# A change to a kernel

A Trainium2 kernel in Tile. Each change is traced through the code before it is run; then its result is given, and at the end why.

## The inputs

From the reference program:

~~~python
D_MODEL = 1024
BATCH = 1
SEQ = 1024
DEPTH = 1
D_RNN = 1024
N_LRU_BLOCKS = 16
LRU_BLOCK = D_RNN // N_LRU_BLOCKS
CONV_WIDTH = 4
LRU_C = 8.0
ATTN_GROUPS = ((128, 1), (512, 4), (2048, 16))
N_GROUPS = len(ATTN_GROUPS)
HEADS_PER_GROUP = 4
HEAD_DIM = 128
ATTN_WIDTH = N_GROUPS * HEADS_PER_GROUP * HEAD_DIM
ATTN_OUT_WIDTH = HEADS_PER_GROUP * HEAD_DIM
ROPE_DIM = HEAD_DIM // 4
ROPE_THETA = 500000.0
Q_BLOCK = 128
N_BRANCHES = 2
D_FF = ((8 * D_MODEL // 3 + 255) // 256) * 256
IN_WIDTH = 2 * D_RNN + 3 * ATTN_WIDTH + N_BRANCHES * D_MODEL
EPS = 1e-6
NEG = -1e30
kernel_name = "hawk_dilated_attn_hybrid_block"
_drawn_inputs = setup_inputs
def setup_inputs(seed: int = 0) -> dict:
    key = jax.random.key(seed)
    ks = jax.random.split(key, 24)
    f32 = jnp.float32
    def nrm(k, shape, fan_in):
        return jax.random.normal(k, shape, f32) * (fan_in ** -0.5)
    def gain(k):
        return 1.0 + 0.02 * jax.random.normal(k, (DEPTH, D_MODEL), f32)
    x = jax.random.normal(ks[0], (BATCH, SEQ, D_MODEL), f32)
    offset = jax.random.randint(ks[1], (BATCH, 1), 0, 4096, dtype=jnp.int32)
    positions = offset + jnp.arange(SEQ, dtype=jnp.int32)[None, :]
    u = jax.random.uniform(ks[2], (DEPTH, D_RNN), f32, 0.9, 0.999)
    a_base = u ** (1.0 / LRU_C)
    lru_lambda = jnp.log(a_base) - jnp.log1p(-a_base)
    return {
        "x": x,
        "positions": positions,
        "pre_mix_norm": gain(ks[3]),
        "w_in": nrm(ks[4], (DEPTH, D_MODEL, IN_WIDTH), D_MODEL),
        "conv_w": nrm(ks[5], (DEPTH, CONV_WIDTH, D_RNN), CONV_WIDTH),
        "conv_b": 0.01 * jax.random.normal(ks[6], (DEPTH, D_RNN), f32),
        "w_rg": nrm(ks[7], (DEPTH, N_LRU_BLOCKS, LRU_BLOCK, LRU_BLOCK), LRU_BLOCK),
        "b_rg": 0.01 * jax.random.normal(ks[8], (DEPTH, D_RNN), f32),
        "w_ig": nrm(ks[9], (DEPTH, N_LRU_BLOCKS, LRU_BLOCK, LRU_BLOCK), LRU_BLOCK),
        "b_ig": 0.01 * jax.random.normal(ks[10], (DEPTH, D_RNN), f32),
        "lru_lambda": lru_lambda,
        "w_lru_proj": nrm(ks[11], (DEPTH, D_RNN, D_MODEL), D_RNN),
        "w_attn_proj": nrm(ks[12], (DEPTH, ATTN_OUT_WIDTH, D_MODEL), ATTN_OUT_WIDTH),
        "w_out": nrm(ks[13], (DEPTH, D_MODEL, D_MODEL), D_MODEL),
        "post_mix_norm": gain(ks[14]),
        "pre_ffn_norm": gain(ks[15]),
        "w_ffn_gate": nrm(ks[16], (DEPTH, D_MODEL, D_FF), D_MODEL),
        "w_ffn_up": nrm(ks[17], (DEPTH, D_MODEL, D_FF), D_MODEL),
        "w_ffn_down": nrm(ks[18], (DEPTH, D_FF, D_MODEL), D_FF),
        "post_ffn_norm": gain(ks[19]),
    }
def setup_inputs(seed=0):
    import zlib
    import numpy as np
    out = dict(_drawn_inputs(seed))
    spreads = {}
    factors = {'b_rg': 8.0,
     'b_ig': 8.0,
     'post_mix_norm': 3.489,
     'pre_ffn_norm': 3.426,
     'post_ffn_norm': 4.918}
    for name, (base, spread) in spreads.items():
        noise = np.random.default_rng([zlib.crc32(name.encode()), seed]).standard_normal(out[name].shape)
        drawn = base * np.exp(spread * noise) if base else spread * noise
        out[name] = __import__('jax').numpy.asarray(drawn.astype(out[name].dtype))
    for name, factor in factors.items():
        out[name] = (out[name] * factor).astype(out[name].dtype)
    return out
~~~

## The kernel

This version passes the check below. Parts that the changes do not touch are left out, as marked.

~~~python
import math
from contextlib import ExitStack, contextmanager
import concourse.bass as bass
import concourse.tile as tile
from concourse import mybir
from concourse._compat import with_exitstack
F32 = mybir.dt.float32
F32R = mybir.dt.float32r
I32 = mybir.dt.int32
AF = mybir.ActivationFunctionType
OP = mybir.AluOpType
PSUM = bass.MemoryType.PSUM
DRAM = bass.MemoryType.DRAM
S = 1024
D = 1024
KT = D // 128
NT = S // 128
NH = 4
NG = 3
DFF = 2816
NF = DFF // 128
EPS = 1e-6
NEG = -1e30
LRU_C = 8.0
QSCALE = 128 ** -0.5
WARM = 16
PRE = 4
# ... lines 28 to 30 left out
HB = (0, 1, 10, 19)
STEPS = tuple((s.split()[0], int(s.split()[1])) for s in "s0 0,e0 2,s1 2,e1 3,st 3,s2 3,e2 5,w2 6,mg 5,w1 6,v0 7,m0 8,a0 8,a1 8,w0 10,a2 11,a3 12,a4 14,a5 14".split(","))
STEPS0 = tuple((s.split()[0], int(s.split()[1])) for s in "s0 -3,e0 -3,s1 -2,e1 -2,st 0,s2 -1,e2 -1,mg 1,w2 1,w1 1,m0 4,w0 5,v0 -1,a0 4,a1 4,a2 5,a3 8,a4 8,a5 8".split(","))
EP0 = 178
EARLYA = ((188, (-3,)),)
EARLYW = ((185, 0), (189, 1))
UT = 2
EARLYP = {6: (0,), 7: (1,)}
ORDER = [(s[0], int(s[1])) for s in "t6 h1 p2 p3 x5 h0 t7 x6 x4 h2 x7 h3".split()]
# ... lines 40 to 43 left out
V_CB, V_BR, V_BI, V_LAM, V_CW, V_GP, V_END = 0, 8, 16, 24, 32, 64, 72
C_ID, C_M, C_M2, C_INV, C_SGN, C_END = 0, 128, 384, 512, 513, 514
def two_pi_parts():
    import numpy as np
    c1 = np.floor(2 * np.pi * 2 ** 9) / 2 ** 9
    c2 = np.floor((2 * np.pi - c1) * 2 ** 22) / 2 ** 22
    c3 = 2 * np.pi - c1 - c2
    return float(c1), float(c2), float(c3)
@with_exitstack
def block(ctx, tc, a, out):
    nc = tc.nc
    V, A, G, T = nc.vector, nc.scalar, nc.gpsimd, nc.tensor
    const = ctx.enter_context(tc.tile_pool(name="const", bufs=1))
    sm = ctx.enter_context(tc.tile_pool(name="sm", bufs=2))
    wctx = ExitStack()
    wp = wctx.enter_context(tc.tile_pool(name="wp", bufs=3, reuse_waits="tile"))
    vctx = ExitStack()
    vp = vctx.enter_context(tc.tile_pool(name="vp", bufs=2, reuse_waits="tile"))
    xctx = ExitStack()
    xf = xctx.enter_context(tc.tile_pool(name="xf", bufs=1, reuse_waits="tile"))
    rctx = ExitStack()
    w0p = rctx.enter_context(tc.tile_pool(name="w0p", bufs=2, reuse_waits="tile"))
    sctx = ExitStack()
    sp = sctx.enter_context(tc.tile_pool(name="sp", bufs=1, reuse_waits="tile"))
    bp = None
    hctx = ExitStack()
    hp = hctx.enter_context(tc.tile_pool(name="hp", bufs=4, side="right", reuse_waits="tile"))
    pp = ctx.enter_context(tc.tile_pool(name="pp", bufs=8, space=PSUM))
    dp = ctx.enter_context(tc.tile_pool(name="dp", bufs=1, space=DRAM))
    def b4(name, dt=F32, shape=(128, 1024)):
        return bp.tile(list(shape), dt, name=name, tag="b4")
    def ps(name="ps"):
        return pp.tile([128, 512], F32, name=name, tag="ps")
    def f(t):
        return t.bitcast(F32)
    def split(src, hi, lo, he=None, le=None):
        if he is G:
            G.tensor_scalar(hi, src, 1.0, 0.0, op0=OP.mult, op1=OP.add)
        else:
            A.activation(hi, src, AF.Copy)
        (le or V).tensor_sub(lo, src, f(hi))
    last_ld = [None]
    def load(dst, src):
        if last_ld[0] is None:
            last_ld[0] = nc.sync.dma_start(dst, src)
        else:
            with tc.issue_after(last_ld[0].ins):
                last_ld[0] = nc.sync.dma_start(dst, src)
    def wraw(name="wraw", shape=(128, 1024)):
        return wp.tile(list(shape), F32, name=name, tag="wraw", bufs=2)
    def load_split(src, hi, lo, he=None, le=None, raw=None):
        raw = raw or wraw()
        load(raw, src)
        split(raw, hi, lo, he, le)
    def wunit(src, n=1024, he=None, le=None, raw=None):
        hi = wp.tile([128, n], F32R, name="whi", tag="whi")
        lo = wp.tile([128, n], F32R, name="wlo", tag="wlo")
        load_split(src, hi, lo, he, le, raw and raw("wr"))
        return hi, lo
    def h_tiles(name):
        ts = [hp.tile([128, 4, 1024], F32R, name=f"{name}{u}", tag="h16") for u in range(2)]
        return ts, [ts[k // 4][:, k % 4, :] for k in range(KT)]
    def mm3(o, terms, first=True, last=True):
        n = len(terms)
        for i, (lh, ll, rh, rl) in enumerate(terms):
            T.matmul(o, lh, rh, start=(first and i == 0), stop=False)
            T.matmul(o, lh, rl, start=False, stop=False)
            T.matmul(o, ll, rh, start=False, stop=(last and i == n - 1))
    def gain_bc(ap, name, eng=None, mk=None):
        t = (mk or b4)(name)
        (eng.dma_start if eng else load)(t, bass.AP(tensor=ap.tensor, offset=ap.offset, ap=[[0, 128], [1, D]]))
        return t
    warm = sm.tile([128, 1], F32, name="warm", bufs=1)
    V.memset(warm, 1.0)
    A.activation(warm, warm, AF.Sqrt)
    epsc = sp.tile([128, 1], F32, name="epsc")
    V.memset(epsc, EPS)
    gneg, gpos = (sp.tile([128, 8], F32, name=n) for n in ("gneg", "gpos"))
    wz = sp.tile([128, 640], F32R, name="wz")
    V.memset(f(wz), 0.0)
    ones = sp.tile([128, 128], F32, name="ones")
    V.memset(ones, 1.0)
    pw = ps("pw")
    def keep_warm(n):
        for i in range(n):
            T.matmul(pw, wz[:, 0:128], wz[:, 128:640], start=True, stop=True)
    keep_warm(WARM)
    A.dma_start(gpos, a["vecs"][:, V_GP:V_END])
    cst = const.tile([128, C_END], F32, name="cst")
    A.dma_start(cst, a["consts"])
    vec = const.tile([128, V_GP], F32, name="vec")
# ... lines 135 to 138 left out
    def vcol(base, i):
        return vec[:, base + i:base + i + 1]
    last_act = [None]
    last_dve = [None]
    last_rb = [None]
    def rstd_of(ss):
        v = sm.tile([128, 1], F32, name="rv", bufs=4)
        V.tensor_scalar(v, ss, 1.0 / D, EPS, op0=OP.mult, op1=OP.add)
        s = sm.tile([128, 1], F32, name="rs", bufs=4)
        last_act[0] = A.activation(s, v, AF.Sqrt)
        r = sm.tile([128, 1], F32, name="rr", bufs=4)
        V.reciprocal(r, s)
        q = sm.tile([128, 1], F32, name="rq", bufs=4)
        V.scalar_tensor_tensor(q, r, v, r, op0=OP.mult, op1=OP.mult)
        V.tensor_scalar(q, q, -0.5, 1.5, op0=OP.mult, op1=OP.add)
        o = sm.tile([128, 1], F32, name="ro", bufs=4)
        last_dve[0] = V.tensor_mul(o, r, q)
        return o
    def norm_rows(src, gain, xn=None):
        if xn is None:
            xn = b4("xn")
        ss = sm.tile([128, 1], F32, name="ss", bufs=4)
        A.activation(xn, src, AF.Square, accum_out=ss)
        V.scalar_tensor_tensor(xn, src, rstd_of(ss), gain, op0=OP.mult, op1=OP.mult)
        return xn
    def nat(t, g):
        if g == 0:
            return t
        if g == 1:
            return t.rearrange("p (n i r) -> p n r i", n=2, r=4)
        return t.rearrange("p (m j) -> p j m", j=8)
    def srt(t, g):
        if g == 0:
            return t
        if g == 1:
            return t.rearrange("p (n r i) -> p n r i", n=2, r=4)
        return t.rearrange("p (j m) -> p j m", j=8)
    def half_in(p, g):
        if g == 0:
            return p
        if g == 1:
            return p.rearrange("p (i r) -> p r i", r=4)
        return p.rearrange("p (m j) -> p j m", j=8)
    def half_out(t, g, u):
        if g < 2:
            v = t[:, 512 * u:512 * u + 512]
            return v if g == 0 else v.rearrange("p (r i) -> p r i", r=4)
        return t.rearrange("p (j m) -> p j m", j=8)[:, :, 64 * u:64 * u + 64]
    def w_terms(w, k_, xh, xl, u, base=0):
        wh, wl = w
        c = slice(512 * u, 512 * u + 512)
        return [(wh[:, base + 128 * k:base + 128 * k + 128], wl[:, base + 128 * k:base + 128 * k + 128],
                 xh[k][:, c], xl[k][:, c]) for k in range(k_)]
    class Quad:
        pool = up = X = None
        P1B, W4 = 2, 1
        NAMES = dict(P1="b11", P2="b21", P6="t2", P7="t3", P5="t1", P3="b22", P4="t4")
        w = None
        def __init__(self, src, out, start=None, done=None):
            self.src, self.out, self.start, self.done = src, out, start, done
        def unit(self, src, names):
            hi = wp.tile([128, 1024], F32R, name="whi", tag="whi")
            lo = wp.tile([128, 1024], F32R, name="wlo", tag="wlo")
            split(src, hi, lo)
            for s, n in enumerate(names):
                c = slice(512 * s, 512 * s + 512)
                self.w[n] = hi[:, c], lo[:, c]
        def raw(self, s, name=None):
            if name:
                raw = Quad.pool.tile([128, 1024], F32, name=name)
            else:
                raw = wp.tile([128, 1024], F32, name="wraw", tag="wraw", bufs=2)
            load(raw, self.src[s])
            return raw
        def pre(self, name=None):
            self.w = {}
            self.unit(self.raw(0, name), ("P1", "P2"))
        def prep(self, first=None):
            r0, r1 = self.raw(0), self.raw(1)
            lo_, hi_ = slice(0, 512), slice(512, 1024)
            sa = Quad.pool.tile([128, 1024], F32, name="sa")
            sb = Quad.pool.tile([128, 1024], F32, name="sb")
            E = first or G
            E.tensor_add(sb[:, lo_], r1[:, lo_], r1[:, hi_])
            E.tensor_sub(sa[:, lo_], sb[:, lo_], r0[:, lo_])
            E.tensor_sub(sa[:, hi_], r0[:, lo_], r1[:, lo_])
            E.tensor_sub(sb[:, hi_], r0[:, hi_], sa[:, lo_])
            if self.w is None:
                self.w = {}
                self.unit(r0, ("P1", "P2"))
            self.unit(sa, ("P6", "P7"))
            self.unit(sb, ("P5", "P3"))
            h4 = Quad.pool.tile([128, 512], F32R, name="w4h", bufs=Quad.W4)
            l4 = Quad.pool.tile([128, 512], F32R, name="w4l")
            split(r1[:, hi_], h4, l4)
            self.w["P4"] = h4, l4
        def mm(self, p):
            bank = ps("pq")
            wh, wl = self.w[p]
            xh, xl = Quad.X[self.NAMES[p]]
            mm3(bank, [(wh[:, 128 * k:128 * k + 128], wl[:, 128 * k:128 * k + 128],
                        xh[:, k, :], xl[:, k, :]) for k in range(4)])
            return bank
        def start_mm(self):
            self.b = self.mm("P1"), self.mm("P2")
        def keep(self):
            self.p1 = Quad.pool.tile([128, 512], F32, name="p1", bufs=Quad.P1B)
            A.activation(self.p1, self.b[0], AF.Copy)
        def head(self):
            self.start_mm()
            self.keep()
        def first(self):
            if self.start:
                self.start()
            self.out(0, 0, self.b[1], self.p1)
        def body(self):
            def plus(bank, x):
                y = Quad.up.tile([128, 512], F32, name="uw", bufs=3)
                V.tensor_add(y, bank, x)
                return y
            u2 = plus(self.mm("P6"), self.p1)
            yield
            w = plus(self.mm("P5"), u2)
            yield
            self.out(0, 1, self.mm("P3"), w)
            yield
            bank = self.mm("P7")
            self.out(1, 1, bank, w)
            v = plus(bank, u2)
            yield
            self.out(1, 0, self.mm("P4"), v)
            if self.done:
                self.done()
            yield
    def run_quads(quads, pre, tick=None, first=None):
        quads[0].prep(first)
        for j in range(pre):
            quads[j].first()
        for j, q in enumerate(quads):
            if j + 1 < len(quads):
                quads[j + 1].prep()
            for _ in q.body():
                if tick:
                    tick()
            if pre <= j + 1 < len(quads):
                quads[j + 1].head()
                if tick:
                    tick()
                quads[j + 1].first()
                if tick:
                    tick()
    rtd = dp.tile([NG, 2, 16, S], F32, name="rtd")
    lv = const.tile([128, 6, 8], F32, name="lv")
    y, e, s_, s2, ac, c8 = (lv[:, i, :] for i in range(6))
    nc8 = e
    def decay_rates():
        lam = vec[:, V_LAM:V_LAM + 8]
        V.scalar_tensor_tensor(e, lam, -1.0, lam, op0=OP.mult, op1=OP.min)
        A.activation(e, e, AF.Exp)
        V.tensor_scalar(y, lam, -1.0, 0.0, op0=OP.mult, op1=OP.max)
        V.tensor_scalar(s2, e, 2.0, None, op0=OP.add)
        V.reciprocal(s_, s2)
        V.tensor_mul(s_, s_, e)
        V.tensor_mul(s2, s_, s_)
        V.tensor_scalar(ac, s2, 1.0 / 17, None, op0=OP.mult)
        for d in (15, 13, 11, 9, 7, 5, 3):
            V.scalar_tensor_tensor(ac, ac, 1.0 / d, s2, op0=OP.add, op1=OP.mult)
        V.scalar_tensor_tensor(ac, ac, 1.0, s_, op0=OP.add, op1=OP.mult)
        V.scalar_tensor_tensor(c8, ac, 2.0, y, op0=OP.mult, op1=OP.add)
        V.tensor_scalar(c8, c8, LRU_C, None, op0=OP.mult)
        V.tensor_scalar(nc8, c8, -1.0, None, op0=OP.mult)
    VT = {}
    vd = dp.tile([2, NG, S, 256], F32, name="vd")
    def v_block(pr, g, u):
        if g == 0:
            return vd[pr, g, 512 * u:512 * u + 512].rearrange("(p t) n -> p t n", t=4)
        if g == 1:
            return vd[pr, g, 512 * u:512 * u + 512].rearrange("(i r) n -> i r n", r=4)
        return vd[pr, g].rearrange("(i r) n -> i r n", r=8)[:, 4 * u:4 * u + 4]
    hth, hTh = h_tiles("hth")
    htl, hTl = h_tiles("htl")
    LO, HI = slice(0, 512), slice(512, 1024)
    def xq(name, shape=(128, 1024)):
        return xf.tile(list(shape), F32, name=name, tag="x", bufs=10)
    X = [xq("x", (128, 2, 512)) for _ in range(10)]
    xt = dict(zip(((0, 0), (0, 1), (1, 2), (1, 3), (2, 0), (2, 1), (1, 0), (1, 1), (0, 2), (0, 3)), X))
    x2 = [xt[2, j] for j in range(2)]
    def pair(ts, j, h):
        return ts[j // 2][:, 2 * (j % 2):2 * (j % 2) + 2, 512 * h:512 * h + 512]
    def x_load(h, j):
        load(xt[h, j], a["xT"][256 * j:256 * j + 256, 512 * h:512 * h + 512].rearrange("(k p) n -> p k n", p=128))
    W0, R0, XN = [], [], []
    def w0_load(j):
        R0.append(wraw() if j < 2 else w0p.tile([128, 1024], F32, name="w0r", tag="w0r"))
        load(R0[j], a["w_v0"][j])
    def w0_split(j):
        if j < 3:
            hi = wp.tile([128, 1024], F32R, name="whi", tag="whi")
            lo = wp.tile([128, 1024], F32R, name="wlo", tag="wlo")
        else:
            hi = sp.tile([128, 1024], F32R, name="w0h")
            lo = sp.tile([128, 1024], F32R, name="w0l")
        for k, c in enumerate((LO, HI)):
            gk = gpos[:, 2 * j + k:2 * j + k + 1]
            G.tensor_scalar(hi[:, c], R0[j][:, c], gk, 1.0, op0=OP.mult, op1=OP.mult)
            last_dve[0] = V.scalar_tensor_tensor(lo[:, c], R0[j][:, c], gk, f(hi[:, c]), op0=OP.mult, op1=OP.subtract)
        W0.append([t.rearrange("p (k n) -> p k n", n=512) for t in (hi, lo)])
    def put(h, j):
        hi = pair(hth, j, h)
        last_act[0] = A.activation(hi, xt[h, j], AF.Copy)
        last_dve[0] = V.tensor_sub(pair(htl, j, h), xt[h, j], f(hi))
    def row_load(t):
        XN.append(sp.tile([128, 1024], F32, name="xn", bufs=4))
        load(XN[t], a["x"][128 * t:128 * t + 128, :])
    def squares(t, ss):
        sq = sp.tile([128, 1024], F32, name="sq")
        last_act[0] = A.activation(sq, XN[t], AF.Square, accum_out=ss[:, t % 4:t % 4 + 1])
    def rates(ss):
        s = sp.tile([128, 4], F32, name="rs4", bufs=2)
        last_act[0] = A.activation(s, ss, AF.Sqrt, bias=epsc, scale=1.0 / D)
        r = sp.tile([128, 4], F32, name="rr4", bufs=2)
        V.reciprocal(r, s)
        e = sp.tile([128, 4], F32, name="re4", bufs=2)
        V.scalar_tensor_tensor(e, ss, D * EPS, r, op0=OP.add, op1=OP.mult)
        V.scalar_tensor_tensor(e, e, 1.0 / D, r, op0=OP.mult, op1=OP.mult)
        V.scalar_tensor_tensor(e, e, -3.0, r, op0=OP.add, op1=OP.mult)
        V.tensor_scalar(r, e, -0.5, None, op0=OP.mult)
        dg = sp.tile([128, 4, 128], F32, name="dg")
        for t in range(4):
            last_dve[0] = V.tensor_scalar(dg[:, t], ident, e[:, t:t + 1], None, op0=OP.mult)
        rb = ps("prb")
        last_rb[0] = T.matmul(rb, ones, dg.rearrange("p t n -> p (t n)"), start=True, stop=True)
        return r, rb
    def normed(h, j, rb):
        for k in range(2):
            x = xt[h, j][:, k]
            V.scalar_tensor_tensor(x, x, gneg[:, 2 * j + k:2 * j + k + 1], rb, op0=OP.mult, op1=OP.mult)
    def v0_mm(bk, h, j):
        def mm(k, t, i):
            c = slice(512 * h + 128 * t, 512 * h + 128 * t + 128)
            x, w = ((hTh, 0), (hTh, 1), (hTl, 0))[i]
            T.matmul(bk[t], x[k][:, c], W0[j][w][:, k % 2], start=(k == 0 and i == 0), stop=(k == KT - 1 and i == 2))
        if j == 0 and h == 0:
            for i in range(3):
                for k in range(2):
                    for t in range(4):
                        mm(k, t, i)
        else:
            for k in range(2 * j, 2 * j + 2):
                for t in range(4):
                    for i in range(3):
                        mm(k, t, i)
    def v0_out(bk, h, r):
        vs = sp.tile([128, 4, 512], F32, name="vs0")
        for t in range(4):
            A.activation(vs[:, t, :], bk[t], AF.Copy, scale=r[:, t:t + 1])
        for pr in range(2):
            G.dma_start(v_block(pr, 0, h), vs[:, :, 256 * pr:256 * pr + 256])
    def x_diff(n):
        for j in range(2):
            b11, b12, b21, b22 = (xt[h, 2 * u + j] for u in range(2) for h in range(2))
            o, p, q = dict(t1=(b11, b12, b11), t2=(x2[j], b22, b11), t4=(b21, b21, x2[j]), t3=(b12, b22, b12))[n]
            last_dve[0] = V.tensor_sub(o, p, q)
    for j in range(4):
        x_load(0, j)
        w0_load(j)
    for t in range(4):
        row_load(t)
    for j in range(2):
        x_load(1, j)
    for t in range(4, NT):
        row_load(t)
    for j in range(2, 4):
        x_load(1, j)
    V.tensor_scalar(gneg, gpos, -0.5, None, op0=OP.mult)
    bk0 = [ps("pv") for _ in range(4)]
    ss = [sp.tile([128, 4], F32, name=f"ss{h}") for h in range(2)]
    for j in range(4):
        if j == 0:
            w0_split(j)
            with tc.issue_after(last_dve[0].ins):
                put(0, j)
        else:
            with tc.issue_after(last_dve[0].ins):
                put(0, j)
                w0_split(j)
        if j < 3:
            v0_mm(bk0, 0, j)
    for t in range(4):
        squares(t, ss[0])
    r0, rb = rates(ss[0])
    with tc.issue_after(last_rb[0].ins):
        v0_mm(bk0, 0, 3)
    for j in range(2):
        put(1, j)
    for t in range(4, NT):
        squares(t, ss[1])
    with tc.issue_after(last_act[0].ins):
        for j in range(2, 4):
            put(1, j)
    for j in range(4):
        normed(0, j, rb)
    bk1 = [ps("pv") for _ in range(4)]
    v0_mm(bk1, 1, 0)
    r1, rb = rates(ss[1])
    with tc.issue_after(last_act[0].ins):
        v0_out(bk0, 0, r0)
    with tc.issue_after(last_rb[0].ins):
        v0_mm(bk1, 1, 1)
    v0_mm(bk1, 1, 2)
    v0_mm(bk1, 1, 3)
    with tc.issue_after(last_dve[0].ins):
        for j in range(4):
            normed(1, j, rb)
        for j in range(4):
            put(0, j)
    v0_out(bk1, 1, r1)
    sctx.close()
    tctx = ExitStack()
    tp = tctx.enter_context(tc.tile_pool(name="tp1", bufs=1, side="right", reuse_waits="tile"))
    X1 = {n: [tp.tile([128, 4, 512], F32R, name=f"{n}{s}1") for s in "hl"] for n in ("t1", "t3", "t4")}
    X1["b11"] = hth[0][:, :, LO], htl[0][:, :, LO]
    X1["t2"] = hth[0][:, :, HI], htl[0][:, :, HI]
    X1["b21"] = hth[1][:, :, LO], htl[1][:, :, LO]
    X1["b22"] = hth[1][:, :, HI], htl[1][:, :, HI]
    def x_split(n, src):
        for j in range(2):
            c = slice(2 * j, 2 * j + 2)
            A.activation(X1[n][0][:, c], src[j], AF.Copy)
            last_dve[0] = V.tensor_sub(X1[n][1][:, c], src[j], f(X1[n][0][:, c]))
    def x_sums(t, fl, x2c, X, names):
        c0 = slice(128 * t - 512, 128 * t - 384)
        c1 = slice(128 * t, 128 * t + 128)
        b11, b12 = fl[0][:, :, c0], fl[0][:, :, c1]
        b21, b22 = fl[1][:, :, c0], fl[1][:, :, c1]
        def put(n, src):
            if n in names:
                hi, lo = X[n][0][:, :, c0], X[n][1][:, :, c0]
                A.activation(hi, src, AF.Copy)
                V.tensor_sub(lo, src, f(hi))
        def diff(o, p, q):
            G.tensor_sub(o, p, q)
            return o
        put("t1", diff(b11, b12, b11))
        put("t2", diff(x2c, b22, b11))
        put("t4", diff(b21, b21, x2c))
        put("t3", diff(b12, b22, b12))
        put("b22", b22)
    def rope_tables():
        whole = [xq("rot") for _ in range(3)]
        pos_i, ang, nn, nh, tmp = (whole[i // 2][:, 384 * (i % 2):384 * (i % 2) + 384] for i in range(5))
        pos_i = pos_i.bitcast(I32)
        pos = a["positions"]
        A.dma_start(pos_i.rearrange("p (g n) -> p g n", g=NG),
                    bass.AP(tensor=pos.tensor, offset=pos.offset, ap=[[384, 8], [0, 16], [1, 384]]))
        V.tensor_copy(ang, pos_i)
        c1, c2, c3 = two_pi_parts()
        MAGIC = 1.5 * 2 ** 23
        V.tensor_scalar(ang, ang, cst[:, C_INV:C_INV + 1], None, op0=OP.mult)
        V.tensor_scalar(nn, ang, 1.0 / (2 * math.pi), MAGIC, op0=OP.mult, op1=OP.add)
        V.tensor_scalar(nn, nn, -MAGIC, None, op0=OP.add)
        V.tensor_scalar(nh, nn, 2.0 ** -11, MAGIC, op0=OP.mult, op1=OP.add)
        V.tensor_scalar(nh, nh, -MAGIC, 2.0 ** 11, op0=OP.add, op1=OP.mult)
        V.tensor_sub(tmp, nn, nh)
        for cc, parts in ((c1, (nh, tmp)), (c2, (nh, tmp)), (c3, (nn,))):
            for part in parts:
                V.scalar_tensor_tensor(ang, part, -cc, ang, op0=OP.mult, op1=OP.add)
        V.tensor_scalar(ang, ang, -math.pi, math.pi, op0=OP.max, op1=OP.min)
        V.scalar_tensor_tensor(tmp, ang, -1.0, ang, op0=OP.mult, op1=OP.min)
        V.tensor_scalar(tmp, tmp, math.pi / 2, None, op0=OP.add)
        A.activation(nn, ang, AF.Sin)
        A.activation(nh, tmp, AF.Sin)
        for s, src in ((0, nh), (1, nn)):
            for g in range(NG):
                (A if s else nc.sync).dma_start(rtd[g, s].rearrange("f (b n) -> b f n", b=8), src[:, 128 * g:128 * g + 128])
    def v_mm(w, n):
        wh, wl = (t.rearrange("p (k n) -> p k n", n=256) for t in w)
        xh, xl = X1[n]
        bk = [ps("pv") for _ in range(2)]
        for q in range(4):
            mm3(bk[q // 2][:, 256 * (q % 2):256 * (q % 2) + 256],
                [(xh[:, k, 128 * q:128 * q + 128], xl[:, k, 128 * q:128 * q + 128], wh[:, k, :], wl[:, k, :])
                     for k in range(4)])
        return bk
    def v_split(src):
        hi = wp.tile([128, 1024], F32R, name="whi", tag="whi")
        lo = wp.tile([128, 1024], F32R, name="wlo", tag="wlo")
        A.activation(hi, src, AF.Copy)
        last_dve[0] = V.tensor_sub(lo, src, f(hi))
        return hi, lo
    def v_start(g):
        return [v_mm(wunit(a["w_v"][0, g - 1, u]), n) for u, n in enumerate(("b11", "b21"))]
    def v_raw(g):
        r = [None] * 5
        for n in (2, 0, 3, 4, 1):
            if g == 1:
                r[n] = xq("vr")
            elif n in (2, 3):
                r[n] = w0p.tile([128, 1024], F32, name="vr", tag="w0r")
            elif n == 1:
                r[n] = xq("vr")
            else:
                r[n] = wraw()
            if n < 4:
                load(r[n], a["w_v"][n // 2, g - 1, n % 2])
        return r
    def v_sums(r):
        a11, a12, a21, a22, s3 = r
        V.tensor_sub(s3, a11, a21)
        V.tensor_add(a21, a21, a22)
        last_dve[0] = V.tensor_sub(a11, a21, a11)
    def v_sum4(r):
        V.tensor_sub(r[1], r[1], r[0])
    def v_quad(g, b, nxt, r, late=(), w1=None):
        def add2(name, bk, x, y=None):
            if y is None:
                y = xq(name)
            for n, c in enumerate((LO, HI)):
                V.tensor_add(y[:, c], bk[n], x[:, c])
            return y
        def out(pr, u, bk, x):
            t = vp.tile([128, 4, 256], F32, name="vs")
            add2(None, bk, x, t.rearrange("p q n -> p (q n)"))
            G.dma_start(vd[pr, g, 512 * u:512 * u + 512].rearrange("(q p) n -> p q n", p=128), t)
        a11, a12, a21, a22, s3 = r
        p1 = xq("vp1")
        for n, c in enumerate((LO, HI)):
            A.activation(p1[:, c], b[0][n], AF.Copy)
        out(0, 0, b[1], p1)
        late = list(late)
        def split_and(src):
            w = v_split(src)
            if late:
                late.pop(0)()
            return w
        u2 = add2("vu", v_mm(w1 or split_and(a11), "t2"), p1)
        w = add2("vw", v_mm(split_and(a21), "t1"), u2)
        out(0, 1, v_mm(split_and(a12), "b22"), w)
        bk = v_mm(v_split(s3), "t3")
        out(1, 1, bk, w)
        v = add2("vw", bk, u2)
        b2 = v_mm(v_split(a22), "t4")
        if nxt:
            nb = v_start(nxt)
        out(1, 0, b2, v)
        return nb if nxt else None
    b = v_start(2)
    r = v_raw(2)
    x_diff("t1")
    x_diff("t2")
    with tc.issue_after(last_dve[0].ins):
        v_sums(r)
    with tc.issue_after(last_dve[0].ins):
        x_split("t2", x2)
    with tc.issue_after(last_dve[0].ins):
        w1 = v_split(r[0])
    with tc.issue_after(last_dve[0].ins):
        x_split("t1", [xt[0, 0], xt[0, 1]])
        put(1, 2)
        x_diff("t3")
        put(1, 3)
    def late_t3():
        with tc.issue_after(last_dve[0].ins):
            v_sum4(r2)
            x_split("t3", [xt[1, 0], xt[1, 1]])
    def late_t4():
        x_diff("t4")
        x_split("t4", [xt[0, 2], xt[0, 3]])
    r2 = r
    b = v_quad(2, b, 1, r, (late_t3, late_t4), w1)
    r = v_raw(1)
    v_sums(r)
    v_sum4(r)
    rope_tables()
    v_quad(1, b, None, r)
    kinds = {n: dp.tile([8, 128, S], F32, name=n + "d") for n in ("xr", "gr", "gl", "ga")}
    qkd = dp.tile([NG, NH, 2, 128, S], F32, name="qkd")
    ld = dp.tile([8, 128, S], F32, name="ld")
    def proj(w0, w1, fn, dst, g=0):
        def start():
            q.fb = [op1.tile([128, 1024], F32, name="fb", bufs=3) for _ in range(2)]
        def out(n, u, bank, add):
            t = q.fb[n]
            o = half_out(t, g, u)
            V.tensor_add(o, half_in(bank, g), half_in(add, g))
            if fn is not None:
                A.activation(o, o, fn)
        def done():
            for n in range(2):
                G.dma_start(dst[n], q.fb[n])
        q = Quad((w0, w1), out, start, done)
        return q
    def wpair(name, fn, i):
        k = {"xr": "w_xr", "gr": "w_gr", "gl": "w_g", "ga": "w_g"}[name]
        b = 2 * i + (8 if name == "ga" else 0)
        return proj(a[k][b], a[k][b + 1], fn, kinds[name][2 * i:2 * i + 2])
    q1 = []
    for i in range(4):
        q1 += [wpair("gr", AF.Gelu_apprx_tanh, i), wpair("xr", None, i)]
    for g in range(NG):
        for h in range(NH):
            q1.append(proj(a["w_q"][4 * g + h], a["w_k"][4 * g + h], None, qkd[g, h], g))
    for n in ("gl", "ga"):
        q1 += [wpair(n, AF.Sigmoid, i) for i in range(4)]
    Quad.X = X1
    def b2(name, dt=F32, shape=(128, 512)):
        return lp.tile(list(shape), dt, name=name, tag="b2")
    LW = {}
    def lru_a(cb, u):
        w = LW[cb, u] = {}
        xr = b2("xr_", F32, (128, 515))
        if u == 0:
            V.memset(xr[:, 0:3], 0.0)
            load(xr[:, 3:515], kinds["xr"][cb, :, 0:512])
        else:
            load(xr, kinds["xr"][cb, :, 509:1024])
        if u == 0:
            raw = b2("gwr", F32, (128, 256))
            load(raw, a["w_gate"][cb // 4, :, 256 * (cb % 4):256 * (cb % 4) + 256])
            gw = b2("gw", F32R)
            split(raw, gw[:, 0:256], gw[:, 256:512])
            LW[cb] = gw
        xc = w["xc"] = b2("xc")
        cw = [vec[:, V_CW + 8 * j + cb:V_CW + 8 * j + cb + 1] for j in range(4)]
        V.tensor_scalar(xc, xr[:, 3:515], cw[3], vcol(V_CB, cb), op0=OP.mult, op1=OP.add)
        for j in range(3):
            V.scalar_tensor_tensor(xc, xr[:, j:j + 512], cw[j], xc, op0=OP.mult, op1=OP.add)
        w["h"], w["l"] = b2("xch", F32R), b2("xcl", F32R)
        split(xc, w["h"], w["l"])
    def lru_b(cb, u):
        w, gw = LW[cb, u], LW[cb]
        gel = b2("gel_")
        load(gel, kinds["gr"][cb, :, 512 * u:512 * u + 512])
        r, i = b2("rt"), b2("it")
        for s, (dst, vb) in enumerate(((r, V_BR), (i, V_BI))):
            p = ps("pgt")
            mm3(p, [(gw[:, 128 * s:128 * s + 128], gw[:, 256 + 128 * s:384 + 128 * s], w["h"], w["l"])])
            A.activation(dst, p, AF.Sigmoid, bias=vcol(vb, cb))
        at_, a2 = b2("at_"), b2("a2_")
        A.activation(at_, r, AF.Exp, scale=nc8[:, cb:cb + 1])
        A.activation(r, r, AF.Tanh, scale=c8[:, cb:cb + 1])
        A.activation(a2, at_, AF.Square)
        V.scalar_tensor_tensor(a2, a2, 1.0, r, op0=OP.add, op1=OP.mult)
        A.activation(a2, a2, AF.Sqrt)
        if u == 0:
            V.memset(a2[:, 0:1], 1.0)
        G.tensor_mul(i, i, w["xc"])
        V.tensor_mul(i, i, a2)
        if u:
            V.scalar_tensor_tensor(i[:, 0:1], at_[:, 0:1], LW[cb, "c"], i[:, 0:1], op0=OP.mult, op1=OP.add)
        V.tensor_tensor_scan(i, at_, i, 0.0, op0=OP.mult, op1=OP.add)
        if u == 0:
            c = LW[cb, "c"] = sm.tile([128, 1], F32, name="carry", bufs=4)
            V.tensor_copy(c, i[:, 511:512])
        G.tensor_mul(i, i, gel)
        G.dma_start(ld[cb, :, 512 * u:512 * u + 512], i)
    RT = {}
    def rotate_load(g, u):
        c = slice(512 * u, 512 * u + 512)
        t = RT[g, u] = [b2(n) for n in ("rq1", "rq2", "rcs", "rsn")]
        for i in range(2):
            load(t[i], qkd[g, :, :, 16 * i:16 * i + 16, c].rearrange("h s p n -> (h s) p n"))
        for i in range(2):
            load(t[2 + i], rtd[g, i, :, c].unsqueeze(0).broadcast_to([8, 16, 512]))
    def rotate(g, u):
        t1, t2, cs, sn = RT.pop((g, u))
        m1, m2 = b2("rm1"), b2("rm2")
        V.tensor_mul(m1, t2, sn)
        V.tensor_mul(m2, t1, sn)
        V.tensor_mul(t1, t1, cs)
        V.tensor_mul(t2, t2, cs)
        V.tensor_sub(t1, t1, m1)
        V.tensor_add(t2, t2, m2)
        c = slice(512 * u, 512 * u + 512)
        for i, t in enumerate((t1, t2)):
            G.dma_start(qkd[g, :, :, 16 * i:16 * i + 16, c].rearrange("h s p n -> (h s) p n"), t)
    def late_rates():
        with tc.issue_after(last_dve[0].ins):
            decay_rates()
    todo = {1: [(late_rates, ())]}
    for n in range(16):
        pair, k = divmod(n, 4)
        unit = (2 * pair + k % 2, k // 2)
        todo.setdefault(LRU0 + LRUD * n, []).append((lru_a, unit))
        todo.setdefault(LRU0 + LRUD * n + 4, []).append((lru_b, unit))
    for n in range(6):
        todo.setdefault(ROPE0 + ROPED * (n - 1), []).append((rotate_load, (n // 2, n % 2)))
        todo.setdefault(ROPE0 + ROPED * n, []).append((rotate, (n // 2, n % 2)))
    clock = [0]
    def tick():
        clock[0] += 1
        for fn, args in todo.pop(clock[0], ()):
            fn(*args)
    for j in range(PRE1):
        q1[j].pre()
        q1[j].start_mm()
    rctx.close()
    xctx.close()
    vctx.close()
    fctx = ExitStack()
    actx, lctx, ectx = ExitStack(), ExitStack(), ExitStack()
    ap = actx.enter_context(tc.tile_pool(name="ap", bufs=2, reuse_waits="tile"))
    lp = lctx.enter_context(tc.tile_pool(name="lp", bufs=B2, reuse_waits="tile"))
    op1 = fctx.enter_context(tc.tile_pool(name="op1", bufs=1, side="right", reuse_waits="tile"))
    Quad.pool = Quad.up = fctx.enter_context(tc.tile_pool(name="qp", bufs=1, side="right", reuse_waits="tile"))
    QK = {}
    ep = None
    def fetch_qk(h, g):
        if (h, g) not in QK and h < NH:
            QK[h, g] = [ebuf("qk") for _ in range(2)]
            for s in range(2):
                load(QK[h, g][s], qkd[g, h, s])
    def ebuf(name):
        return ep.tile([128, 1024], F32, name=name, tag="e")
    PB = {}
    ST = {}
    def has_prev(g, tt):
        return (g == 0 and tt > 0) or (g == 1 and tt >= 4)
    def scores(h, g, i):
        fetch_qk(h, g)
        q, k = QK[h, g]
        if h not in ST:
            ST[h] = {"J": ap.tile([128, 2, 3, 8], F32, name="J")}
        if i == 0:
            ST[h]["mx", g] = ap.tile([128, 8], F32, name="mx", bufs=3)
            ST[h]["pb", g] = {}
        mx = ST[h]["mx", g]
        W = 128 if g == 2 else 256
# ... lines 767 to 788 left out
        for s, lo in enumerate(los):
            tt = per * i + s
            mk = mask2 if g == 2 else mask01[:, lo:]
            last_dve[0] = V.tensor_tensor_reduce(PB[h, g, tt][:, lo:], p[:, W * s + lo:W * s + W], mk, 1.0, -3.0e38,
                                   op0=OP.add, op1=OP.max, accum_out=mx[:, tt:tt + 1])
    def expo(h, g):
        J = ST[h]["J"]
        if g == 2:
            nm, dn = J[:, 0, 2, :], J[:, 1, 2, :]
        else:
            st = ap.tile([128, 2, 8], F32, name=f"st{g}")
# ... lines 800 to 812 left out
    def stats0(h):
        J = ST[h]["J"]
        p = ps("ptr")
        T.transpose(p[0:16, 0:128], ST[h][0].rearrange("p s t -> p (s t)"), ident)
        rw = ap.tile([16, 128], F32, name="rw", bufs=1)
        A.activation(rw, p[0:16, 0:128], AF.Copy)
        for s in range(2):
            A.dma_start(J[:, s, 0, :], rw[8 * s:8 * s + 8, :])
    def merge(h):
        J = ST[h]["J"]
        nM = ap.tile([128, 8], F32, name="nM")
        V.tensor_tensor(nM, J[:, 0, 0, :], J[:, 0, 1, :], op=OP.min)
        V.tensor_tensor(nM, nM, J[:, 0, 2, :], op=OP.min)
        e = ap.tile([128, 3, 8], F32, name="je")
        V.tensor_sub(e, nM[:, None, :].to_broadcast([128, 3, 8]), J[:, 0])
        A.activation(e, e, AF.Exp)
        w = ap.tile([128, 3, 8], F32, name="jw")
        V.tensor_mul(w, e, J[:, 1])
        z = ap.tile([128, 8], F32, name="jz")
# ... lines 832 to 835 left out
        rw = ap.tile([8, 128], F32, name="rwc", bufs=1)
        G.dma_start(rw, e[:, 0, :])
        c1 = ap.tile([128, 8], F32, name="cw1")
# ... lines 839 to 842 left out
    def merge0(h):
        p = ps("ptr")
        T.transpose(p[:, 0:8], ST[h]["c"][0], ident[0:8, 0:8])
        c0 = ap.tile([128, 8], F32, name="cw0")
        A.activation(c0, p[:, 0:8], AF.Copy)
        ST[h]["c"][0] = c0
    OT = {}
    def weigh(h, g):
        for tt in range(8):
            pbt = PB[h, g, tt]
            if g < 2 and not has_prev(g, tt):
                pbt = pbt[:, 128:]
            G.tensor_scalar(pbt, pbt, ST[h]["c"][g][:, tt:tt + 1], 1.0, op0=OP.mult, op1=OP.mult)
    def values(pr, g, u):
        if (pr, g, u) not in VT:
            VT[pr, g, u] = rbuf("vt", "r0" if g == 2 or (g == 1 and u) else "r2").rearrange("p (t n) -> p t n", n=256)
            load(VT[pr, g, u], v_block(pr, g, u))
        return VT[pr, g, u]
    def attend(h):
# ... lines 862 to 875 left out
        for job in jobs + [None]:
            if job is not None:
# ... lines 878 to 882 left out
                pts = ptp.tile([128, 512], F32, name="pts")
# ... lines 884 to 907 left out
    def at(c, fn, *args):
        plan.setdefault(c, []).append((fn, args))
    def run(gen, n):
        for _ in range(n):
            next(gen, None)
    def after(c):
        for fn, args in plan.pop(c, ()):
            fn(*args)
# ... lines 916 to 930 left out
    def open_ep():
        nonlocal ep
        lctx.close()
        ep = ectx.enter_context(tc.tile_pool(name="ep", bufs=6, reuse_waits="tile"))
    todo.setdefault(EP0, []).append((open_ep, ()))
    YL = {}
    def yl_weights(nb):
        YL[nb] = wunit(a["w_lp"][nb])
# ... lines 939 to 948 left out
    bp = bctx.enter_context(tc.tile_pool(name="bp", bufs=B4, reuse_waits="tile"))
    ptp = bctx.enter_context(tc.tile_pool(name="ptp", bufs=3, reuse_waits="tile"))
    hctx = ExitStack()
    rp = hctx.enter_context(tc.tile_pool(name="rp", bufs=1, side="right", reuse_waits="tile"))
    def rbuf(name, tag, dt=F32):
        return rp.tile([128, 1024], dt, name=name, tag=tag, bufs=4)
# ... lines 955 to 960 left out
    m1d = dp.tile([KT, 128, S], F32, name="m1d")
    mixd = dp.tile([KT, 128, S], F32, name="mixd")
    x1d = dp.tile([S, D], F32, name="x1d")
    def yl_fetch(nb):
        if nb < KT:
            if nb not in YL:
                YL[nb] = wunit(a["w_lp"][nb])
            YL[nb] = YL[nb], b4("mix")
            load(YL[nb][1], kinds["gl"][nb])
    def yl_chain(nb, u, half):
        w, mx = YL[nb]
        c = slice(512 * u, 512 * u + 512)
        if half == 0:
            YL["p"] = ps("py")
        py = YL["p"]
        mm3(py, w_terms(w, KT, lTh, lTl, u)[4 * half:4 * half + 4], half == 0, half == 1)
        if half:
            V.tensor_mul(mx[:, c], py, mx[:, c])
            if u:
                G.dma_start(m1d[nb], mx)
# ... lines 981 to 1010 left out
            py = ps("py")
# ... lines 1012 to 1019 left out
    xp_ = right.enter_context(tc.tile_pool(name="xp_", bufs=1, side="right", reuse_waits="tile"))
    XB = {n: [xp_.tile([128, 4, 512], F32R, name=f"{n}{s}") for s in "hl"] for n in ("b11", "b21")}
    h2ctx = ExitStack()
    h2p = h2ctx.enter_context(tc.tile_pool(name="h2p", bufs=1, side="right", reuse_waits="tile"))
    h2f = [h2p.tile([128, 4, 1024], F32, name=f"h2f{u}") for u in range(2)]
    wo = []
    G0 = 2
    def post_norm(bk, gain, resid, dst=None):
        y = b4("y")
        s2 = sm.tile([128, 2], F32, name="ss2", bufs=4)
        for n in range(2):
            A.activation(y[:, 512 * n:512 * n + 512], bk[n], AF.Square, accum_out=s2[:, n:n + 1])
        ss = sm.tile([128, 1], F32, name="ss", bufs=4)
# ... lines 1033 to 1043 left out
    XN = {}
    def e_post(t, bk):
        xt = ebuf("xt2")
        load(xt, a["x"][128 * t:128 * t + 128, :])
        y = post_norm(bk, gpm, xt)
        G.dma_start(x1d[128 * t:128 * t + 128, :], y)
        xn = None
        if t >= NT - 2:
            xn = wp.tile([128, 1024], F32, name="xnw", tag=("whi", "wlo")[t % 2])
        XN[t] = norm_rows(y, gpre, xn)
# ... lines 1054 to 1067 left out
    def mix_split(src, shape):
        hi = wp.tile(shape, F32R, name="mhi", tag="whi")
        lo = wp.tile(shape, F32R, name="mlo", tag="wlo")
        load_split(src, hi, lo, raw=wraw("mraw", shape))
        return hi, lo
    FO = {}
    def hidden(i):
        def start():
            FO[i] = op.tile([128, 4, 512], F32, name="fo", bufs=2)
        def gate(n, u, bank, add):
            g = FO[i][:, 2 * n + u, :]
            V.tensor_add(g, bank, add)
            A.activation(g, g, AF.Silu)
        def up(n, u, bank, add):
            g = FO[i][:, 2 * n + u, :]
            ut = op.tile([128, 512], F32, name="ut", bufs=UT)
            V.tensor_add(ut, bank, add)
            G.tensor_mul(g, g, ut)
        def sums():
            g = FO[i]
            s = op.tile([128, 3, 512], F32, name="fs", bufs=1)
            G.tensor_add(s[:, 0], g[:, 1], g[:, 3])
            G.tensor_sub(g[:, 1], g[:, 0], g[:, 1])
            G.tensor_sub(s[:, 1], s[:, 0], g[:, 0])
            G.tensor_sub(s[:, 2], g[:, 2], s[:, 1])
            G.dma_start(fd[i, :, 0:4], g)
            G.dma_start(fd[i, :, 4:7], s)
# ... lines 1095 to 1098 left out
    def pre(j):
        quads[j].pre((None, None, None, None)[j])
# ... lines 1101 to 1114 left out
    def mix_tile(t):
        return mix_split(mixd[:, :, 128 * t:128 * t + 128].rearrange("k p n -> p k n"), [128, KT, 128])
# ... lines 1117 to 1137 left out
    tp = left.enter_context(tc.tile_pool(name="tp", bufs=1, reuse_waits="tile"))
    fp = left.enter_context(tc.tile_pool(name="fp", bufs=1, reuse_waits="tile"))
    for n in ("t2", "t3", "t1", "b22", "t4"):
        XB[n] = [tp.tile([128, 4, 512], F32R, name=f"{n}{s}") for s in "hl"]
    Quad.pool, Quad.X, Quad.P1B, Quad.W4 = fp, XB, PRE, 2
    fd = dp.tile([NF // 2, 128, 7, 512], F32, name="fd")
    def x_cols(t):
        x2 = fp.tile([128, 512], F32, name="x2", bufs=2).rearrange("p (k n) -> p k n", k=4)
        x_sums(t, h2f, x2, XB, XB)
    for step, j in ORDER:
        {"p": pre, "h": lambda q: quads[q].head(), "t": e_turn, "x": x_cols}[step](j)
    h2ctx.close()
    octx = ExitStack()
    op = octx.enter_context(tc.tile_pool(name="op", bufs=1, side="right", reuse_waits="tile"))
    Quad.up = op
    run_quads(quads, PRE)
    LAST = 2
    LOOK = 2
    EARLY = 1
    NP = NF // 2
    GROUPS = [(0,)] + [(i, i + 1) for i in range(1, NP, 2)]
    def down(bk, t, i, w):
        ts = slice(128 * t, 128 * t + 128)
        ah, al, bh, bl = w
        o = bk[t]
        T.matmul(o, ah[:, ts], bh, start=(i == 0), stop=False)
        T.matmul(o, ah[:, ts], bl, start=False, stop=False)
        T.matmul(o, al[:, ts], bh, start=False, stop=(i == NP - 1))
    def four():
        return [ps("pd") for _ in range(4)]
    banks = four()
    for i in range(EARLY):
        raw = wp.tile([128, 1024], F32, name="wraw", tag="wraw", bufs=2)
        load(raw[:, LO], fd[i, :, 0])
        load(raw[:, HI], a["w_dn"][256 * i:256 * i + 128, LO])
        hi = wp.tile([128, 1024], F32R, name="whi", tag="whi")
        lo = wp.tile([128, 1024], F32R, name="wlo", tag="wlo")
# ... lines 1175 to 1181 left out
    yp = ctx.enter_context(tc.tile_pool(name="yp", bufs=1, reuse_waits="tile"))
    gl = ctx.enter_context(tc.tile_pool(name="gl", bufs=1, reuse_waits="tile"))
    ys = [[yp.tile([128, 1024], F32, name=f"y{u}{t}") for t in range(4)] for u in range(2)]
    gpf = yp.tile([128, 1024], F32, name="gpf")
    ya, yb = ys
    W = {}
    def w_down(g, odd, c):
        n = len(GROUPS[g])
        if (g, odd) not in W:
            W[g, odd] = gl.tile([128, n, 1024], F32, name="wd", tag=("we", "wo")[odd], bufs=len(GROUPS))
        r = 256 * GROUPS[g][0]
        load(W[g, odd][:, :, c], a["w_dn"][r:r + 256 * n, c].rearrange("(g o p) c -> o p g c", o=2, p=128)[odd])
    def fop(src, name, n):
        hi = gl.tile([128, n, 512], F32R, name=name + "h", tag=name + "h", bufs=LOOK + 1)
        lo = gl.tile([128, n, 512], F32R, name=name + "l", tag=name + "l", bufs=LOOK + 1)
        split(src, hi, lo)
        return hi, lo
    def operands(p, g):
        i, n = GROUPS[g][0], len(GROUPS[g])
        ar = gl.tile([128, n, 512], F32, name="ar", tag="ar", bufs=2)
# ... lines 1202 to 1220 left out
    def square(y, n):
        c = slice(512 * n, 512 * n + 512)
        q = gl.tile([128, 512], F32, name="sq", tag="sq", bufs=2)
        A.activation(q, y[:, c], AF.Square, accum_out=SS[id(y)][:, n:n + 1])
    def gained(u, t, n):
        c, co = (slice(512 * k, 512 * k + 512) for k in (n, n ^ u))
        G.tensor_mul(ys[u][t][:, c], ys[u][t][:, c], gpf[:, co])
    def scale(u, t):
        s2 = SS[id(ys[u][t])]
        ss = sm.tile([128, 1], F32, name="ss", bufs=4)
        V.tensor_add(ss, s2[:, 0:1], s2[:, 1:2])
        RS[u, t] = rstd_of(ss)
    def finish(u, t):
        y = ys[u][t]
        tk = slice(512 * u + 128 * t, 512 * u + 128 * t + 128)
        xt = x1r.pop(0)
        r = RS[u, t]
        for n in range(2):
            c = slice(512 * n, 512 * n + 512)
            co = slice(512 * (n ^ u), 512 * (n ^ u) + 512)
            V.scalar_tensor_tensor(y[:, c], y[:, c], r, xt[:, co], op0=OP.mult, op1=OP.add)
            (nc.sync, A)[n].dma_start(out[tk, co], y[:, c])
    x1r = []
    def load_x1(q):
        x = gl.tile([128, 2, 1024], F32, name="x1r", tag="we", bufs=len(GROUPS))
        load(x, x1d[256 * q:256 * q + 256, :].rearrange("(g p) c -> p g c", p=128))
        x1r.extend(x[:, k] for k in range(2))
    SS, RS = {}, {}
    for y in ya + yb:
        SS[id(y)] = yp.tile([128, 2], F32, name="ssg", bufs=8)
# ... lines 1251 to 1275 left out
    BLOCK = {"P1": 0, "P2": 2, "P3": 6, "P6": 5, "P7": 1, "P5": 4, "P4": 3}
    steps = [(p, g) for p in BLOCK for g in range(EARLY if p == "P1" else 0, len(GROUPS))]
    ops = {}
    def fetch(n):
        if n < len(steps):
            ops[steps[n]] = operands(*steps[n])
# ... lines 1282 to 1311 left out
def _lay_out(i):
# ... lines 1313 to 1315 left out
    def nblocks(w):
        k, n = w.shape
        return np.ascontiguousarray(
            w.reshape(k // 128, 128, n // 128, 128).transpose(2, 1, 0, 3).reshape(n // 128, 128, k))
    def cols(v):
        return v.reshape(8, 128).T
    def token_orders(p):
        g1 = p.reshape(2, 128, 4).transpose(0, 2, 1)
        g2 = p.reshape(128, 8).T
        return np.ascontiguousarray(np.stack([v.reshape(8, 128) for v in (p, g1, g2)], axis=1))
# ... lines 1326 to 1363 left out
    c[:, C_INV] = np.tile(inv, 8)
    c[:, C_SGN] = np.tile(np.repeat(np.array([-1.0, 1.0], f32), 16), 4)
    o["consts"] = c
    return o
def INV_FREQ(np):
    return np.array([1, 0.440366596, 0.193922743, 0.0853971019, 0.0376060307, 0.0165604409, 0.00729266461, 0.00321144611, 0.00141421356, 0.000622772437, 0.000274248188, 0.000120769735, 5.31829573e-05, 2.34199997e-05, 1.03133852e-05, 4.54167048e-06], np.float32)
def kernel(**inputs):
# ... lines 1371 to 1377 left out
    for name, v in _lay_out(inputs).items():
        arrays[f"in_{name}"] = v
        args[name] = nc.dram_tensor(f"in_{name}", v.shape, _mybir.dt.from_np(v.dtype), kind="ExternalInput").ap()
    out = nc.dram_tensor("out", (S, D), _mybir.dt.float32, kind="ExternalOutput").ap()
    with _tile.TileContext(nc) as tc:
        block(tc, args, out)
    r = _run(nc, [arrays], core_ids=[0])
    return r.results[0]["out"].reshape(1, S, D)
~~~

## The check

Each version is built for the chip and then run in the instruction-level simulator with its race detector on. The run must end, and the outputs must be finite and agree with the reference within bounds. A version can fail by a data race, a semaphore race, a deadlock, NaN or inf, wrong values, a read of memory that it has not written, or a refusal by the build. The simulator fills memory that was never written with NaN and refuses most reads of bytes that still belong to an earlier tile. Tile gives a tile its slot at its first write; tiles of one tag take their slots in the order in which the code first writes them, while other ready work may be reordered; a deadlock over slots is found when the kernel is built.

## Change 1, to the kernel above

~~~diff
--- before.py
+++ after.py
@@ -323,6 +323,8 @@
     X = [xq("x", (128, 2, 512)) for _ in range(10)]
     xt = dict(zip(((0, 0), (0, 1), (1, 2), (1, 3), (2, 0), (2, 1), (1, 0), (1, 1), (0, 2), (0, 3)), X))
     x2 = [xt[2, j] for j in range(2)]
+    for x in x2:
+        V.memset(x[:, 0, 0:1], 0.0)
     def pair(ts, j, h):
         return ts[j // 2][:, 2 * (j % 2):2 * (j % 2) + 2, 512 * h:512 * h + 512]
     def x_load(h, j):
@@ -597,13 +599,15 @@
         put(1, 2)
         x_diff("t3")
         put(1, 3)
+    early = last_dve[0].ins
     def late_t3():
         with tc.issue_after(last_dve[0].ins):
             v_sum4(r2)
             x_split("t3", [xt[1, 0], xt[1, 1]])
     def late_t4():
-        x_diff("t4")
-        x_split("t4", [xt[0, 2], xt[0, 3]])
+        with tc.issue_after(early):
+            x_diff("t4")
+            x_split("t4", [xt[0, 2], xt[0, 3]])
     r2 = r
     b = v_quad(2, b, 1, r, (late_t3, late_t4), w1)
     r = v_raw(1)
~~~

### Trace

1. The diff, hunk by hunk.
- Hunk 1 adds two VectorE memsets of `x[:, 0, 0:1]`, one fp32 column on 128 partitions, on `x2[0] = xt[2,0] = X[4]` and `x2[1] = xt[2,1] = X[5]`. Pool `xf`, tag `"x"`, `bufs=10`, shape (128, 2, 512).
- Hunk 2a records `early = last_dve[0].ins` after `put(1, 3)`.
- Hunk 2b puts `x_diff("t4")` and `x_split("t4", ...)` under `tc.issue_after(early)`. It touches `xt[0,2]`, `xt[0,3]`, `x2` and `X1["t4"]`.

2. The memset operands are fp32 SBUF, 128 partitions, offset 0, on VectorE, with no input: legal. `x_diff("t2")` later writes the whole tile with `V.tensor_sub(x2[j], b22, b11)`. That is a write after write on one tile, which Tile tracks. The readers, `x_split("t2", x2)` and the t4 subtraction, follow that full write, so the zero is overwritten.

3. Does the earlier first write exhaust the slots of tag `"x"`? The first-write order was (0,0..3), (1,0..3), then X[4], X[5] at `x_diff("t2")`. It is now X[4], X[5], (0,0..3), (1,0..3). That is ten tiles in ten slots, so none waits. The pool size is unchanged. The VectorE neighbours are `V.memset(ones, 1.0)` before and `V.tensor_scalar(gneg, ...)` after, with omitted lines 135 to 138 just after the former. The memsets wait on nothing, so they block neither. Under a strict ring, slot order would now have X[4], X[5] first, so later tiles need a check.

4. The next `xq` tiles, in first-write order: `vr` (r[1] of `v_raw(2)`), `vp1`, `vu`, `vw`, the second `vw`, then five `vr` tiles of `v_raw(1)`. Last use of each X tile:
- (0,0), (0,1): `x_split("t1")`.
- (1,2): `put(1, 2)` or `x_diff("t3")`. (1,3): `put(1, 3)`.
- (1,0), (1,1): `late_t3`.
- (0,2), (0,3), X[4], X[5]: `late_t4`.

Before `v_quad` four slots come free, and `vr`, `vp1`, `vu`, `vw` need four. This count is the same as before the change when slots come from the free pool.

5. What if the eleventh tile, `vr`, inherits the slot of the first-written tile? Before the change that was (0,0), freed at t1. Now it is X[4], freed by the t4 subtraction of j = 0.
- `vr` is read by `v_sum4(r2)` in `late_t3`, under `issue_after` of `v_split(a21)`'s subtraction. (`w1` is given, so the first `split_and` is on a21.)
- `vp1` would take X[5], freed by the j = 1 subtraction. `vu` needs `vp1`.
- `late_t4` is traced after `v_split(a12)`, and a12 is `vr` itself.
- If t4 were tied behind `v_split(a12)` there would be a cycle. It is tied only to `early`.

6. The edge in hunk 2b. `put(1, 3)` ends with `last_dve[0] = V.tensor_sub(pair(htl, j, h), ...)`, so `early` is a VectorE instruction traced before `v_quad`. The edges run from the four VectorE subtractions of t4 to it, which point backwards in trace order. The ScalarE copies get no edge. The data inputs of t4 are `xt[0,2+j]`, last read by `put(0, 2+j)`, and `x2[j]`, written by t2. None depends on `vr`, `vp1` or `vu`. So t4 may run right after `early` and release X[4] and X[5]; the dependency graph alone has no cycle under either allocation rule.

7. Does `early` itself depend on a waiting tile? Its block follows `v_split(r[0])`, which follows `x_split("t2")` and `v_sums(r)`. `v_sums` reads a11, a21, a22 and writes s3: r[0] and r[4] from `wraw`, r[2] and r[3] from `w0p`. It leaves r[1] untouched.

The sync queue is the remaining path. The load of r[1] comes last in the order (2, 0, 3, 4, 1). The next loads are `v_start(1)` and `v_raw(1)`, chained behind it by `issue_after`, and t4 needs neither. A stalled r[1] load therefore holds back nothing that t4 requires.

On ScalarE, a waiting `vp1` copy needs the two VectorE differences for its slot. Those need no ScalarE work beyond `put(1, 3)`.

8. Side effect on `last_dve`. `late_t4` still updates it as before, and `late_t3` still reads the same value. `x_split("t4")` writes `X1["t4"]` before `v_mm(v_split(a22), "t4")` reads it in trace order, and Tile orders that read. No arithmetic changes, and no wait is removed.

9. Weighing. No operand is illegal, no read is moved before its write, and values are unchanged. The riskiest new access is the memset of X[4] and X[5], which changes slot order and could make `vr` and `vp1` wait on t4. It is closed by `with tc.issue_after(early):`, which ties t4 only to `put(1, 3)`, and by ten tiles fitting ten slots. The residual risk is a slot deadlock at build from the scheduler's choices. The forecast is a pass.

Verdict before the run: it passes the check (chance of passing: 80 in 100).

### Result

The version passed the check.

## Why change 1 passed

A near version deadlocked:

~~~text
DeadlockException: Deadlock detected!
Tile x_129 (needed by I-629, InstTensorTensor from kernel.py::401) is waiting for a slot of tag 'x' (without tag= or offset=, a tile's tag is its name) of pool 'xf' (bufs=10); all of that tag's slots are held by vr_624, x_124, x_125, x_126, x_127, x_128, x_130, x_131, x_132, x_133.
If the tiles on a line above must be live at the same time, raise bufs= for their tag or give some of them another tag.
  line 1384, in kernel: with _tile.TileContext(nc) as tc:
~~~

From that version to this one:

~~~diff
--- before.py
+++ after.py
@@ -324,4 +324,6 @@
     xt = dict(zip(((0, 0), (0, 1), (1, 2), (1, 3), (2, 0), (2, 1), (1, 0), (1, 1), (0, 2), (0, 3)), X))
     x2 = [xt[2, j] for j in range(2)]
+    for x in x2:
+        V.memset(x[:, 0, 0:1], 0.0)
     def pair(ts, j, h):
         return ts[j // 2][:, 2 * (j % 2):2 * (j % 2) + 2, 512 * h:512 * h + 512]
~~~

Tag `"x"` of pool `xf` has `bufs=10` and ten `X` tiles. The rule is Tile's slot rule stated with the check: a tile gets its slot at its first write. Eight `X` tiles are first written by `x_load`. Without the memsets, `x2[0]` and `x2[1]` are first written only in `x_diff("t2")`, yet `v_raw(2)` is traced before it and loads `r[1] = xq("vr")`, the eleventh tile made of the tag but the ninth first written. That load can take a slot meant for `x2`.

The near version's message shows it: `vr_624` and nine `x` tiles hold all ten slots, and `x_129`, the sixth of `x_124` to `x_133` and so `X[5] = x2[1]`, waits for an InstTensorTensor, likely the j = 1 subtraction of t2. `vr` is freed only after `v_sum4` in `late_t3` and `v_split(a12)`, behind the chain through `x_split("t2", x2)`, which needs `x2[1]`.

`V.memset(x[:, 0, 0:1], 0.0)` gives both `x2` tiles their slots first, so `vr` waits until one of the ten is released, such as `xt[0,0]` after the t1 split. The full write by t2 overwrites the zero.

The original kernel has the same loads and no memset. Its t4, however, is not tied to `early`: the j = 0 half of t4 needs only `xt[0,2]` and `x2[0]`, so it can run and release `xt[0,2]` to `x2[1]`. In the near version the edge puts t4 behind `put(1, 3)`, which is tied behind `w1` and so behind `x_split("t2", x2)`, which needs `x2[1]`; that closes the cycle.

On a chip. No chip run of this version is shown, and a pass in the simulator leaves that open.

The trace in hindsight. Step 3 decided it with ten tiles in ten slots, but the trace treated the memset as the hazard; it is the safeguard. Step 3 is false in "(1,0..3), then X[4], X[5]": the `vr` load of `v_raw(2)` is traced before `x_diff("t2")`, so `vr` came ninth and `x2` tenth and eleventh. Step 5 is right that the first-written tile was `(0,0)`, but it takes `vr` as the eleventh tile before the change too, where the eleventh was `x2[1]`. Step 9's "closed by `with tc.issue_after(early):`" is wrong: the near version has that edge and deadlocked, and "ties t4 only to `put(1, 3)`" misses that this puts t4 behind `x_split("t2", x2)` as well. Step 5's ring rule was a guess; step 3's neighbours touched left-out lines. The pass settles the build-deadlock doubt.

To carry over. When a change reorders work around a tag with more tiles than `bufs`, list the tiles by first write, loads included, not by `tile()` call. Check that no later tile takes the last free slot of the tag while its release, and that of every other tile holding a slot of the tag, depends on a tile that still has none.
